# A change to a kernel

A Trainium2 kernel in raw Bass for eight cores. Each change is traced through the code before it is run; then its result is given, and at the end why.

## The reference

~~~python
import math
import jax, jax.numpy as jnp
from jax import lax
import numpy as np
D_MODEL = 1024
BATCH = 16
SEQ = 2048
DEPTH = 1
MIX_WIDTH = D_MODEL
ATTN_WIDTH = D_MODEL // 2
SGU_WIDTH = MIX_WIDTH - ATTN_WIDTH
HEAD_DIM = 64
N_HEADS = ATTN_WIDTH // HEAD_DIM
N_KV = 2
GQ = N_HEADS // N_KV
KV_WIDTH = N_KV * HEAD_DIM
WINDOW = 128
BLK = 128
SGU_GROUPS = 8
SGU_GROUP_DIM = SGU_WIDTH // SGU_GROUPS
CHUNK = 128
D_FF = ((8 * D_MODEL // 3) + 127) // 128 * 128
CONV_WIDTH = 3
PLE_DIM = 256
IN_WIDTH = ATTN_WIDTH + 2 * KV_WIDTH + 2 * SGU_WIDTH
RMS_EPS = 1e-6
LN_EPS = 1e-5
NEG_INF = -1e30
kernel_name = "hymba_style_swa_sgu_convffn_ple_encoder"
def rmsnorm(x, g):
    xf = x.astype(jnp.float32)
    y = xf * lax.rsqrt(jnp.mean(xf * xf, axis=-1, keepdims=True) + RMS_EPS)
    return (y * g.astype(jnp.float32)).astype(x.dtype)
def layernorm(x, g, b):
    xf = x.astype(jnp.float32)
    mu = jnp.mean(xf, axis=-1, keepdims=True)
    var = jnp.mean(jnp.square(xf - mu), axis=-1, keepdims=True)
    y = (xf - mu) * lax.rsqrt(var + LN_EPS)
    return (y * g.astype(jnp.float32) + b.astype(jnp.float32)).astype(x.dtype)
def alibi_slopes(n_heads):
    return jnp.exp2(-8.0 * jnp.arange(1, n_heads + 1, dtype=jnp.float32) / n_heads)
def band_blocks(t, nb):
    b = t.shape[0]
    tp = jnp.pad(t, ((0, 0), (BLK, BLK), (0, 0), (0, 0)))
    tp = tp.reshape(b, nb + 2, BLK, t.shape[2], t.shape[3])
    return jnp.concatenate([tp[:, :-2], tp[:, 1:-1], tp[:, 2:]], axis=2)
def windowed_gqa(q, k, v, sink):
    b, s = q.shape[0], q.shape[1]
    nb = s // BLK
    qb = q.reshape(b, nb, BLK, N_KV, GQ, HEAD_DIM)
    kb = band_blocks(k, nb)
    vb = band_blocks(v, nb)
    scores = jnp.einsum('bnqkgd,bnskd->bnkgqs', qb, kb).astype(jnp.float32)
    scores = scores * (HEAD_DIM ** -0.5)
    qi = jnp.arange(BLK)[:, None]
    kj = jnp.arange(3 * BLK)[None, :]
    dist = jnp.abs(qi + BLK - kj)
    key_pos = jnp.arange(nb)[:, None] * BLK - BLK + jnp.arange(3 * BLK)[None, :]
    valid = (dist <= WINDOW)[None] & ((key_pos >= 0) & (key_pos < s))[:, None, :]
    slopes = alibi_slopes(N_HEADS).reshape(N_KV, GQ)
    bias = -slopes[:, :, None, None] * dist.astype(jnp.float32)
    scores = jnp.where(valid[None, :, None, None], scores + bias[None, None], NEG_INF)
    sink_l = sink.astype(jnp.float32).reshape(N_KV, GQ)[None, None, :, :, None, None]
    m = jnp.maximum(jnp.max(scores, axis=-1, keepdims=True), sink_l)
    e = jnp.exp(scores - m)
    denom = jnp.sum(e, axis=-1, keepdims=True) + jnp.exp(sink_l - m)
    probs = (e / denom).astype(v.dtype)
    o = jnp.einsum('bnkgqs,bnskd->bnqkgd', probs, vb)
    return o.reshape(b, s, N_HEADS * HEAD_DIM)
def chunked_sgu(zu, zv, ln_g, ln_b, w_s, b_s):
    b, s = zu.shape[0], zu.shape[1]
    nc = s // CHUNK
    u = jax.nn.gelu(zu, approximate=True)
    vv = layernorm(jax.nn.gelu(zv, approximate=True), ln_g, ln_b)
    vv = vv.reshape(b, nc, CHUNK, SGU_GROUPS, SGU_GROUP_DIM)
    mixed = jnp.einsum('hts,bnshc->bnthc', w_s, vv) + b_s.T[None, None, :, :, None]
    return u * mixed.reshape(b, s, SGU_WIDTH)
def dwconv3_centred(h, w, bias):
    hp = jnp.pad(h, ((0, 0), (1, 1), (0, 0)))
    return hp[:, :-2] * w[0] + hp[:, 1:-1] * w[1] + hp[:, 2:] * w[2] + bias
def setup_inputs(seed: int = 0) -> dict:
    key = jax.random.key(seed)
    ks = jax.random.split(key, 24)
    f32 = jnp.float32
    nrm = lambda k, shape, scale: jax.random.normal(k, shape, f32) * scale
    gain = lambda k, shape: 1.0 + 0.02 * jax.random.normal(k, shape, f32)
    return {
        "x": jax.random.normal(ks[0], (BATCH, SEQ, D_MODEL), f32),
        "p": jax.random.normal(ks[1], (DEPTH, BATCH, SEQ, PLE_DIM), f32),
        "g_mix": gain(ks[2], (DEPTH, D_MODEL)),
        "w_in": nrm(ks[3], (DEPTH, D_MODEL, IN_WIDTH), D_MODEL ** -0.5),
        "attn_sink": nrm(ks[4], (DEPTH, N_HEADS), 0.5),
        "sgu_ln_g": gain(ks[5], (DEPTH, SGU_WIDTH)),
        "sgu_ln_b": nrm(ks[6], (DEPTH, SGU_WIDTH), 0.02),
        "sgu_w": nrm(ks[7], (DEPTH, SGU_GROUPS, CHUNK, CHUNK), CHUNK ** -0.5),
        "sgu_b": 1.0 + nrm(ks[8], (DEPTH, SGU_GROUPS, CHUNK), 0.02),
        "g_attn_out": gain(ks[9], (DEPTH, ATTN_WIDTH)),
        "g_sgu_out": gain(ks[10], (DEPTH, SGU_WIDTH)),
        "w_out": nrm(ks[11], (DEPTH, MIX_WIDTH, D_MODEL), MIX_WIDTH ** -0.5),
        "g_ffn": gain(ks[12], (DEPTH, D_MODEL)),
        "w_up": nrm(ks[13], (DEPTH, D_MODEL, 2 * D_FF), D_MODEL ** -0.5),
        "conv_w": nrm(ks[14], (DEPTH, CONV_WIDTH, D_FF), CONV_WIDTH ** -0.5),
        "conv_b": nrm(ks[15], (DEPTH, D_FF), 0.02),
        "w_down": nrm(ks[16], (DEPTH, D_FF, D_MODEL), D_FF ** -0.5),
        "g_ple": gain(ks[17], (DEPTH, D_MODEL)),
        "w_ple_gate": nrm(ks[18], (DEPTH, D_MODEL, D_MODEL), D_MODEL ** -0.5),
        "w_ple_proj": nrm(ks[19], (DEPTH, PLE_DIM, D_MODEL), PLE_DIM ** -0.5),
        "g_final": gain(ks[20], (D_MODEL,)),
    }
def reference(x, p, g_mix, w_in, attn_sink, sgu_ln_g, sgu_ln_b, sgu_w, sgu_b,
              g_attn_out, g_sgu_out, w_out, g_ffn, w_up, conv_w, conv_b, w_down,
              g_ple, w_ple_gate, w_ple_proj, g_final):
    b, s, _ = x.shape
    h = x
    splits = [ATTN_WIDTH, ATTN_WIDTH + KV_WIDTH, ATTN_WIDTH + 2 * KV_WIDTH,
              ATTN_WIDTH + 2 * KV_WIDTH + SGU_WIDTH]
    for i in range(DEPTH):
        a = rmsnorm(h, g_mix[i])
        z = a @ w_in[i]
        q, k, v, zu, zv = jnp.split(z, splits, axis=-1)
        q = q.reshape(b, s, N_HEADS, HEAD_DIM)
        k = k.reshape(b, s, N_KV, HEAD_DIM)
        v = v.reshape(b, s, N_KV, HEAD_DIM)
        attn_o = windowed_gqa(q, k, v, attn_sink[i])
        sgu_o = chunked_sgu(zu, zv, sgu_ln_g[i], sgu_ln_b[i], sgu_w[i], sgu_b[i])
        merged = jnp.concatenate([rmsnorm(attn_o, g_attn_out[i]),
                                  rmsnorm(sgu_o, g_sgu_out[i])], axis=-1)
        h = h + merged @ w_out[i]
        c = rmsnorm(h, g_ffn[i])
        gate, val = jnp.split(c @ w_up[i], 2, axis=-1)
        gate = dwconv3_centred(gate, conv_w[i], conv_b[i])
        h = h + (jax.nn.gelu(gate, approximate=True) * val) @ w_down[i]
        pg = jax.nn.sigmoid(rmsnorm(h, g_ple[i]) @ w_ple_gate[i])
        h = h + (p[i] @ w_ple_proj[i]) * pg
    return rmsnorm(h, g_final)
~~~

## The kernel

This version passes the check below. Parts that the changes do not touch are left out, as marked.

~~~python
import numpy as np
import concourse.bass as bass
import concourse.mybir as mybir
from concourse.bass_utils import run_bass_kernel_spmd
dt = mybir.dt
AF = mybir.ActivationFunctionType
ALU = mybir.AluOpType
F32, BF16 = dt.float32, dt.bfloat16
ESZ = {dt.float32: 4, dt.bfloat16: 2, dt.uint8: 1, dt.int32: 4, dt.uint32: 4,
       dt.float16: 2, dt.uint16: 2, dt.int16: 2}
GRAN = 64
SCRATCH = 4096
SB_BYTES = 219 * 1024
NLANE = 8
class Op:
    __slots__ = ("src", "idx", "issuer", "emit", "waits", "signals", "clock", "inc", "what")
class Sched:
# ... lines 18 to 38 left out
        self.psum = nc.alloc_psum_tensor("ps", [128, 8, 512], dt.float32)
        self.ps_rr = 0
        self.n_waits = 0
    def sb_view(self, off, shape, dtype):
        n = int(np.prod(shape))
        nb = n * ESZ[dtype]
        assert off % ESZ[dtype] == 0 and off + nb <= SB_BYTES, (off, nb)
        v = self.big[:, off:off + nb].bitcast(dtype)
        if len(shape) == 2:
            v = v.rearrange("p (a b) -> p a b", a=shape[0])
        elif len(shape) == 3:
            v = v.rearrange("p (a b c) -> p a b c", a=shape[0], b=shape[1])
        return v
    def ps_pair(self):
        b = 2 * (self.ps_rr % 4)
        self.ps_rr += 1
        return b
    def ps_bank(self, b, dtype=dt.float32):
# ... lines 57 to 76 left out
    def _record(self, src, issuer, emit, reads, writes, inc, deps=(), what=None):
        op = Op()
        op.src, op.issuer, op.emit, op.inc = src, issuer, emit, inc
# ... lines 80 to 84 left out
        wg = [self._granules(ap) for ap in writes]
        wg = wg + [g for g in rg if g[0]]
        rg = [g for g in rg if not g[0]]
        for (ps, a, b) in rg:
            np.maximum(need, self.sbW[a:b].max(axis=0), out=need)
        for (ps, a, b) in wg:
# ... lines 91 to 103 left out
        for s in np.nonzero(need > know)[0]:
# ... lines 105 to 107 left out
            waits.append((sname, int(need[s])))
# ... lines 109 to 114 left out
        for (ps, a, b) in rg:
            self.sbR[a:b, si] = op.idx
        for (ps, a, b) in wg:
# ... lines 118 to 126 left out
    def dma(self, q, out, in_, after=(), deps=(), **kw):
        lane = self.lanes[q][self.lane_rr[q] % NLANE]
        self.lane_rr[q] += 1
        reads = ([in_] if "DRam" not in type(in_.tensor).__name__ else []) + list(after)
        writes = [out] if "DRam" not in type(out.tensor).__name__ else []
        op = self._record(lane, q, lambda e: e.dma_start(out=out, in_=in_, **kw), reads, writes, 16, deps=deps, what=("dma", (out, in_), {}))
        op.signals = True
        return op
    def emit_all(self, final_wait_ops=()):
# ... lines 136 to 147 left out
        with ExitStack() as st:
            sems = {s: st.enter_context(nc.semaphore(f"s_{s}")) for s in used}
            block = st.enter_context(nc.Block())
            def run(ename):
                def body(e):
                    for o in self.stream[ename]:
# ... lines 154 to 156 left out
                        if o.signals:
                            ins.then_inc(sems[o.src], o.inc)
                    if ename == "sp":
                        for o in final_wait_ops:
                            e.wait_ge(sems[o.src], cnt[o.src][o.idx])
# ... lines 162 to 167 left out
class Ring:
    def __init__(self, views):
        self.v = views
        self.i = 0
    def next(self):
        r = self.v[self.i % len(self.v)]
        self.i += 1
        return r
D = 1024
SEQ = 2048
NSEQ = 2
NTOK = NSEQ * SEQ
NBLK = NTOK // 128
NPAIR = NBLK // 2
SB = SEQ // 128
DFF = 2816
NFC = 22
PW = 256
UPG = [(0, 4), (4, 4), (8, 4), (12, 4), (16, 3), (19, 3)]
RMS_EPS = 1e-6
LN_EPS = 1e-5
CK, CV, CZ = 512, 640, 768
WIN_COLS = 1792
def build_nc():
    nc = bass.Bass("TRN2", target_bir_lowering=False, dynamic_dma_scratch_size=SCRATCH)
# ... lines 193 to 206 stand in the diff
    ind_d = din("ind16", [16, 512])
    wsT_d = din("wsT", [128, 8 * 128])
    dtab_d = din("dtab", [128, 3 * 128])
    ident_d = din("ident", [128, 128])
    sink_d = din("sink", [8])
    lng_d = din("lng", [512])
    lnb_d = din("lnb", [512])
# ... lines 214 to 220 stand in the diff
        return S.op(eng, lambda e: getattr(e, fname)(*args, **kw), reads=r, writes=w, what=(fname, args, kw))
    def alloc(shape, dtype, align=64):
        n = int(np.prod(shape)) * ESZ[dtype]
        off = (top[0] + align - 1) // align * align
        top[0] = off + n
        assert top[0] <= SB_BYTES, f"SBUF overflow {top[0]}"
        return S.sb_view(off, shape, dtype)
    W_OFF = 0
    U_OFF = 45056
    Y_OFF = U_OFF + 19 * 4096
    G_OFF = U_OFF + 22 * 4096
    C_OFF = G_OFF + 20480
    wina = S.sb_view(W_OFF, [8, CZ], BF16)
    winb = S.sb_view(W_OFF + 8 * CZ * 2, [8, 1024], BF16)
    wout = S.sb_view(W_OFF + 8 * WIN_COLS * 2, [8, D], BF16)
    dn = S.sb_view(W_OFF, [NFC, D], BF16)
    upgs, upvs = [], []
    for (c0, G) in UPG:
        o = U_OFF + c0 * 4096
        upgs.append(S.sb_view(o, [8, G * 128], BF16))
        upvs.append(S.sb_view(o + 8 * G * 128 * 2, [8, G * 128], BF16))
    wg = S.sb_view(G_OFF, [8, D], BF16)
    wp = S.sb_view(G_OFF + 16384, [2, D], BF16)
    top[0] = C_OFF
    ident = alloc([128], BF16)
    gvec = alloc([32], F32)
    convp = alloc([NFC, 4], F32)
    nhalf = alloc([16], F32)
# ... lines 249 to 289 stand in the diff
        I("pool", "tensor_tensor", dst, t, nhalf[:, 0:k], ALU.pow, r=[t, nhalf], w=[dst])
    def ps(b, k=1):
        return S.psum[:, b:b + k, :].rearrange("p a b -> p (a b)")
    def scale_rows(wv, gcol):
# ... lines 294 to 335 stand in the diff
        pend.append((count[0] + k, fn))
    def flush(limit):
        while True:
            due = [p for p in pend if p[0] <= limit]
            if not due:
                return
            for p in due:
                pend.remove(p)
                p[1]()
    def job(fn, *a):
        flush(count[0])
# ... lines 347 to 369 stand in the diff
    for va in va_r:
        I("dve", "memset", va[:, :, :, 64:65], 1.0, w=[va])
    I("act", "activation", expsink[:, :], sinkb[:, :], AF.Exp, r=[sinkb], w=[expsink])
    for j in range(3):
# ... lines 374 to 400 stand in the diff
        b = S.ps_pair()
        pk, pv = ps(b), ps(b + 1)
        xT = xT_r[i % 2]
# ... lines 404 to 410 stand in the diff
            ts = slice(bb * 128, (bb + 1) * 128)
# ... lines 412 to 418 stand in the diff
              rs[:, bb:bb + 1], None, ALU.mult, r=[pv, rs], w=[va[:, bb, :, :]])
    qslot = {}
    def Q(i, half):
        if half == 0:
            qslot[i] = S.ps_pair()
        b = qslot[i]
        pq = ps(b + half)
        xT = xT_r[i % 2]
        for cc in range(2):
            c = 2 * half + cc
            for k in range(8):
                I("pe", "matmul", pq[:, cc * PW:(cc + 1) * PW], wina[:, k, c * 128:(c + 1) * 128], xT[:, k, :], start=(k == 0), stop=(k == 7),
                  r=[wina[:, k, c * 128:(c + 1) * 128], xT[:, k, :]], w=[pq])
# ... lines 432 to 465 stand in the diff
            g, c = h // 4, h % 4
# ... lines 467 to 474 stand in the diff
        den, rden = st[:, 0:8], st[:, 8:16]
        den4 = den.rearrange("p (g h) -> p g h", g=2)
# ... lines 477 to 487 stand in the diff
        st = stat_ring.next()
        def sq():
            I("act", "activation", dst[:, :], src[:, :], AF.Square, accum_out=st[:, 0:1], r=[src], w=[st[:, 0:1], dst])
            pool_rstd(st[:, 1:2], st[:, 0:1], 512, RMS_EPS)
            I("pool", "tensor_scalar", dst[:, :], src[:, :], st[:, 1:2], 1.0, ALU.mult, ALU.mult, r=[src, st[:, 1:2]], w=[dst])
        later(2, sq)
    gv_of, nn_of = {}, {}
    def UVZ(n):
        i, bb = n // 2, n % 2
        b = S.ps_pair()
        xT, ts = xblk(i, bb)
        for half in range(2):
            c0 = half * 512
            for k in range(8):
                I("pe", "matmul", ps(b + half), xT[:, k, ts], winb[:, k, c0:c0 + 512], start=(k == 0), stop=(k == 7),
                  r=[xT[:, k, ts], winb[:, k, c0:c0 + 512]], w=[ps(b + half)])
        gvu = gvu_r.next()
        gv_of[n] = gvu
        rs = rsx_r[i % 4][:, bb:bb + 1]
        I("act", "activation", gvu[:, :], ps(b, 2), AF.Gelu_apprx_tanh, scale=rs, r=[ps(b, 2), rs], w=[gvu])
        st = stat_ring.next()
# ... lines 509 to 515 stand in the diff
            I("dve", "bn_stats", bst, gv, r=[gv], w=[bst])
            I("dve", "bn_aggr", mv, bst, r=[bst], w=[mv])
            pool_rstd(rln, mv[:, 1:2], 1, LN_EPS)
            I("dve", "scalar_tensor_tensor", t2[:, :], gv, mv[:, 0:1], lng_bc[:, :], ALU.subtract, ALU.mult,
              r=[gv, mv, lng_bc], w=[t2])
        def bfn():
            I("dve", "scalar_tensor_tensor", nn[:, :], t2[:, :], rln, lnb_bc[:, :], ALU.mult, ALU.add,
              r=[t2, rln, lnb_bc], w=[nn])
        later(1, a)
        later(2 if bb == 0 else 4, bfn)
    def MIX(n):
        i, bb = n // 2, n % 2
        psb = ps(S.ps_pair())
        nn = nn_of.pop(n)
        for hh in range(8):
            cs = slice(hh * 64, (hh + 1) * 64)
            I("pe", "matmul", psb[:, cs], wsT[:, hh, :], nn[:, cs], start=(hh == 0), stop=False, skip_group_check=True,
              r=[wsT[:, hh, :], nn[:, cs]], w=[psb])
# ... lines 534 to 540 stand in the diff
    def transp(src, dst, b, c0):
        pb = ps(b).bitcast(BF16)
        for c in range(len(src)):
            s = src[c]
            I("pe", "transpose", pb[:, (c0 + c) * 128:(c0 + c + 1) * 128], s, ident[:, :], r=[s, ident], w=[ps(b)])
        return pb
    def T(n):
        b = S.ps_pair()
        aos, sgs = aos_of.pop(n), sgs_r[n % 2]
        src = [aos[:, c * 128:(c + 1) * 128] for c in range(4)] + [sgs[:, c * 128:(c + 1) * 128] for c in range(4)]
        pb = transp(src, None, b, 0)
        mT = mT_r.next()
        mT_of[n] = mT
        I("dve", "tensor_copy", mT[:, :, :], pb.rearrange("p (c t) -> p c t", c=8), r=[ps(b)], w=[mT])
    st_of = {}
    def OUT(n):
        b = S.ps_pair()
        mT = mT_of.pop(n)
        for half in range(2):
            hs = slice(half * 512, (half + 1) * 512)
# ... lines 561 to 582 stand in the diff
    def norm_to(src, dst, dstw):
        st = stat_ring.next()
        I("act", "activation", dst[:, :], src[:, :], AF.Square, accum_out=st[:, 0:1], r=[src], w=[st[:, 0:1], dst])
        pool_rstd(st[:, 1:2], st[:, 0:1], D, RMS_EPS)
        I("pool", "tensor_scalar", dst[:, :], src[:, :], st[:, 1:2], 1.0, ALU.mult, ALU.mult, r=[src, st[:, 1:2]], w=[dst])
    def prepA(b):
        hA = hA_r.next()
        S.dma("sp", hA[:, :], h_d[b * 128:(b + 1) * 128, :], deps=[st_of[b]])
        cb = cb_r.next()
        cb_of[b] = cb
        later(2, lambda: norm_to(hA, cb, None))
    def prepT(b):
        w, bb = b // 2, b % 2
        cb = cb_of.pop(b)
        p = S.ps_pair()
        pb = transp([cb[:, c * 128:(c + 1) * 128] for c in range(8)], None, p, 0)
        cT = cT_r[w % 2]
        o = 1 + bb * 128
        I("act", "activation", cT[:, :, o:o + 128], pb.rearrange("p (c t) -> p c t", c=8), AF.Copy, r=[ps(p)], w=[cT[:, :, o:o + 128]])
        oth = cT_r[(w + 1) % 2]
        if bb == 0:
            if w % WPS == 0:
                I("dve", "memset", cT[:, :, 0:1], 0.0, w=[cT[:, :, 0:1]])
            else:
                I("dve", "tensor_copy", cT[:, :, 0:1], oth[:, :, PW:PW + 1], r=[oth[:, :, PW:PW + 1]], w=[cT[:, :, 0:1]])
                I("dve", "tensor_copy", oth[:, :, PW + 1:PW + 2], cT[:, :, 1:2], r=[cT[:, :, 1:2]], w=[oth[:, :, PW + 1:PW + 2]])
        elif w % WPS == WPS - 1:
            I("dve", "memset", cT[:, :, PW + 1:PW + 2], 0.0, w=[cT[:, :, PW + 1:PW + 2]])
    tail_u = [None]
    def U(w, ci):
        gi = max(g for g in range(6) if UPG[g][0] <= ci)
# ... lines 614 to 643 left out
    def load_hR(b):
        assert len(live) < 4
        live.append(b)
        hR = hR_r.next()
        hR_of[b] = hR
        S.dma("sp", hR[:, :], h_d[b * 128:(b + 1) * 128, :], deps=[st_of[b]])
    def DN(b, half):
        bb = b % 2
        if half == 0:
            dslot[b] = S.ps_pair()
        p = dslot[b]
        hs = slice(half * 512, (half + 1) * 512)
        for ci in range(NFC):
            u = uT[:, ci, bb * 128:(bb + 1) * 128]
            I("pe", "matmul", ps(p + half), u, dn[:, ci, hs], start=(ci == 0), stop=(ci == NFC - 1),
              r=[u, dn[:, ci, hs]], w=[ps(p + half)])
        if half == 1:
            hR = hR_of[b]
# ... lines 662 to 669 stand in the diff
        norm_to(hR_of[b], db, None)
    def TD(b):
        db = db_of.pop(b)
        p = S.ps_pair()
        pb = transp([db[:, c * 128:(c + 1) * 128] for c in range(8)], None, p, 0)
        dT = dT_r.next()
        dT_of[b] = dT
        I("dve", "tensor_copy", dT[:, :, :], pb.rearrange("p (c t) -> p c t", c=8), r=[ps(p)], w=[dT])
    out_stores = []
    def P3(b):
        w, bb = b // 2, b % 2
        dT = dT_of.pop(b)
        pT = pT_r[w % 2]
# ... lines 683 to 696 left out
        I("act", "activation", sg[:, :], ps(p, 2), AF.Tanh, scale=0.5, r=[ps(p, 2)], w=[sg])
        I("dve", "scalar_tensor_tensor", sg[:, :], sg[:, :], 1.0, ps(q, 2), ALU.add, ALU.mult, r=[sg, ps(q, 2)], w=[sg])
        I("dve", "scalar_tensor_tensor", hR[:, :], sg[:, :], 0.5, hR[:, :], ALU.mult, ALU.add, r=[sg, hR], w=[hR])
        st = stat_ring.next()
        def sq():
            jk = sg[:, 0:D // 2].bitcast(BF16)
            I("act", "activation", jk, hR[:, :], AF.Square, accum_out=st[:, 0:1], r=[hR], w=[st[:, 0:1], jk])
            pool_rstd(st[:, 1:2], st[:, 0:1], D, RMS_EPS)
        def fin():
            I("dve", "scalar_tensor_tensor", hR[:, :], hR[:, :], st[:, 1:2], gfin_bc[:, :], ALU.mult, ALU.mult,
              r=[hR, st[:, 1:2], gfin_bc], w=[hR])
            out_stores.append(S.dma("sp", out_d[b * 128:(b + 1) * 128, :], hR[:, :]))
# ... lines 709 to 826 stand in the diff
_NC_CACHE = {}
def _host_layout(inp):
    f = np.float32
    w_in = np.asarray(inp["w_in"][0], f)
# ... lines 831 to 837 stand in the diff
    gvec = np.ascontiguousarray(np.concatenate([pk(inp["g_mix"][0]), pk(inp["g_ffn"][0]), pk(inp["g_ple"][0]), pk(g_mrg)], axis=1))
    cw = np.concatenate([np.asarray(inp["conv_w"][0], f), np.asarray(inp["conv_b"][0], f)[None]], axis=0)
    convp = np.ascontiguousarray(cw.reshape(4, NFC, 128).transpose(2, 1, 0).reshape(128, NFC * 4))
    bs8 = np.ascontiguousarray(np.asarray(inp["sgu_b"][0], f))
    ind16 = np.ascontiguousarray(np.tile(np.kron(np.eye(8, dtype=f), np.ones((1, 64), f)), (2, 1)))
    wsT = np.ascontiguousarray(np.asarray(inp["sgu_w"][0], f).transpose(2, 0, 1).reshape(128, 8 * 128))
    s_ = np.arange(128)[:, None, None]
    j_ = np.arange(3)[None, :, None]
    q_ = np.arange(128)[None, None, :]
# ... lines 847 to 858 stand in the diff
        "lng": np.ascontiguousarray(inp["sgu_ln_g"][0], dtype=f),
        "lnb": np.ascontiguousarray(inp["sgu_ln_b"][0], dtype=f),
        "gfin": np.ascontiguousarray(inp["g_final"], dtype=f),
    }
def kernel(**inputs):
    x = np.asarray(inputs["x"], np.float32)
    p = np.asarray(inputs["p"], np.float32)[0]
    common = _host_layout(inputs)
    if "nc" not in _NC_CACHE:
        _NC_CACHE["nc"] = build_nc()
    nc = _NC_CACHE["nc"]
    in_maps = []
    for c in range(8):
# ... lines 872 to 879 stand in the diff
~~~

## The check

Each version is built for the chip and then run in the instruction-level simulator with its race detector on. The run must end, and the outputs must be finite and agree with the reference within bounds. A version can fail by a data race, a semaphore race, a deadlock, NaN or inf, wrong values, a read of memory that it has not written, or a refusal by the build. The simulator fills memory that was never written with NaN and refuses most reads of bytes that still belong to an earlier tile.

## Change 1, to the kernel above

~~~diff
--- before.py
+++ after.py
@@ -193,14 +193,15 @@
     def din(name, shape):
         return nc.dram_tensor(name, list(shape), F32, kind="ExternalInput").ap()
     x_d = din("x", [NTOK, D])
-    xT_d = din("xT", [NSEQ, D, SEQ])
-    pT_d = din("pT", [NSEQ, 256, SEQ])
-    win_d = din("w_in_r", [D, WIN_COLS])
-    wout_d = din("w_out", [D, D])
-    wup_d = din("w_up", [D, 2 * DFF])
-    wdn_d = din("w_down", [DFF, D])
-    wpg_d = din("w_pg", [D, D])
-    wpp_d = din("w_pp", [256, D])
+    xT_d = din("xT", [NPAIR, 128, 8 * PW])
+    pT_d = din("pT", [NPAIR, 128, 2 * PW])
+    wina_d = din("w_in_a", [128, 8 * CZ])
+    winb_d = din("w_in_b", [128, 8 * 1024])
+    wout_d = din("w_out", [128, 8 * D])
+    wup_d = din("w_up", [128, 16 * DFF])
+    wdn_d = din("w_down", [128, NFC * D])
+    wpg_d = din("w_pg", [128, 8 * D])
+    wpp_d = din("w_pp", [128, 2 * D])
     gvec_d = din("gvec", [128, 32])
     convp_d = din("convp", [128, NFC * 4])
     bs8_d = din("bs8", [8, 128])
@@ -214,7 +215,6 @@
     gfin_d = din("gfin", [D])
     out_d = nc.dram_tensor("out", [NTOK, D], F32, kind="ExternalOutput").ap()
     h_d = nc.dram_tensor("hmid", [NTOK, D], F32, kind="Internal").ap()
-    rs_d = nc.dram_tensor("rsx", [NTOK, 1], F32, kind="Internal").ap()
     S = Sched(nc)
     top = [0]
     def I(eng, fname, *args, r=(), w=(), **kw):
@@ -249,41 +249,44 @@
     stat_ring = Ring([alloc([16], F32) for _ in range(24)])
     X_OFF = top[0]
     g_mix, g_ffn, g_ple, g_mrg = gvec[:, 0:8], gvec[:, 8:16], gvec[:, 16:24], gvec[:, 24:32]
-    xs_r = Ring([alloc([D], F32) for _ in range(2)])
+    x_r = [alloc([D], F32) for _ in range(8)]
     xT_r = [alloc([8, PW], BF16) for _ in range(2)]
-    rsb_r = [alloc([PW], F32) for _ in range(3)]
+    top[0] += 64
+    qT_r = [alloc([4, PW], BF16)]
+    junk = alloc([D], BF16)
+    R_OFF = top[0]
+    rsb_r = [alloc([PW], F32) for _ in range(2)]
+    expb = alloc([3, D], BF16)
+    qT_r.append(alloc([4, PW], BF16))
+    kz_r = [alloc([2, PW], BF16) for _ in range(2)]
+    va_r = [alloc([2, 2, 65], BF16) for _ in range(2)]
+    aos_r = [alloc([512], BF16) for _ in range(2)]
+    sgs_r = [alloc([512], BF16)]
+    mT_r = Ring([alloc([8, 128], BF16) for _ in range(2)])
     rsx_r = [alloc([4], F32) for _ in range(4)]
-    junk = alloc([D], BF16)
-    expb = alloc([3, D], BF16)
-    expsink = alloc([8], F32)
-    sinkb = alloc([8], F32)
-    qT_r = [alloc([4, PW], BF16) for _ in range(2)]
-    kz_r = [alloc([2, PW], BF16) for _ in range(3)]
-    va_r = [alloc([2, 2, 65], BF16) for _ in range(3)]
-    ao_r = Ring([alloc([512], F32) for _ in range(2)])
-    aos_r = Ring([alloc([512], BF16) for _ in range(2)])
-    sgs_r = [alloc([512], BF16) for _ in range(2)]
-    mT_r = Ring([alloc([8, 128], BF16) for _ in range(2)])
-    xr_r = Ring([alloc([D], F32) for _ in range(2)])
-    E_OFF = top[0]
-    E_r = Ring([alloc([3, D], BF16) for _ in range(1)])
     X_END = top[0]
     top[0] = Y_OFF
     gvu_r = Ring([alloc([D], F32) for _ in range(2)])
-    t2_r = Ring([alloc([512], F32) for _ in range(1)])
+    t2 = alloc([512], F32)
     nn_r = Ring([alloc([512], BF16) for _ in range(2)])
-    sgo_r = Ring([alloc([512], F32) for _ in range(2)])
+    sgo = alloc([512], F32)
+    ao = sgo
     wsT = alloc([8, 128], BF16)
     lng_bc = alloc([512], F32)
     lnb_bc = alloc([512], F32)
     bs2x = alloc([128], BF16)
     ind16 = alloc([512], BF16)
-    E_r.v.append(alloc([3, D], BF16))
-    assert top[0] <= C_OFF, top[0]
-    dtab = S.sb_view(E_OFF, [3, 128], F32)
-    bsf = S.sb_view(E_OFF + 1536, [128], F32)
-    bsd = S.sb_view(E_OFF + 2048, [128], F32)
-    bslo = S.sb_view(E_OFF + 2560, [128], BF16)
+    ones = alloc([128], BF16)
+    E_r = Ring([alloc([D], BF16) for _ in range(4)])
+    dg = alloc([4, 128], BF16)
+    rsh_r = [alloc([2], BF16) for _ in range(2)]
+    rsl_r = [alloc([2], F32) for _ in range(2)]
+    expsink = alloc([8], F32)
+    sinkb = alloc([8], F32)
+    sgs_r.append(alloc([512], BF16))
+    assert top[0] <= C_OFF, top[0] - C_OFF
+    dtab = E_r.v[0].bitcast(F32)[:, 0:384].rearrange("p (j q) -> p j q", j=3)
+    bsf, bsd, bslo = E_r.v[1].bitcast(F32)[:, 0:128], E_r.v[1].bitcast(F32)[:, 128:256], E_r.v[2][:, 0:128]
     def pool_rstd(dst, ss, n, eps, k=1):
         t = stat_ring.next()[:, 0:k]
         I("pool", "tensor_scalar", t, ss, 1.0 / n, eps, ALU.mult, ALU.add, r=[ss], w=[t])
@@ -294,42 +297,33 @@
         I("dve", "tensor_scalar", wv, wv, gcol, None, ALU.mult, r=[wv, gcol], w=[wv])
     def wdma(dst, src):
         S.dma("pool", dst, src)
-    def kp(src):
-        return src.rearrange("(k p) n -> p k n", p=128)
-    def load_xs(b):
-        xs = xs_r.next()
-        S.dma("sp", xs[:, :], x_d[b * 128:(b + 1) * 128, :])
-        return xs
+    def wk(dst, src, k0, k1, n):
+        wdma(dst[:, k0:k1, :], src[:, k0 * n:k1 * n].rearrange("p (k n) -> p k n", n=n))
+    def load_x(n):
+        S.dma("sp", x_r[n % 8][:, :], x_d[n * 128:(n + 1) * 128, :])
     def load_xT(i):
-        s, t0 = (2 * i) // SB, ((2 * i) % SB) * 128
-        wdma(xT_r[i % 2][:, :, :], kp(xT_d[s, :, t0:t0 + PW]))
-    xss_of = {}
+        wdma(xT_r[i % 2][:, :, :], xT_d[i].rearrange("p (k t) -> p k t", k=8))
     def stats_x(i):
-        xss_of[i] = [load_xs(2 * i + bb) for bb in range(2)]
-    def stats_y(i):
-        xss = xss_of.pop(i)
-        rsx = rsx_r[i % 4]
+        rsx, rsh, rsl = rsx_r[i % 4], rsh_r[i % 2], rsl_r[i % 2]
         st = stat_ring.next()
         for bb in range(2):
-            xs = xss[bb]
+            xs = x_r[(2 * i + bb) % 8]
             ss = st[:, bb:bb + 1]
             I("act", "activation", junk[:, :], xs[:, :], AF.Square, accum_out=ss, r=[xs], w=[ss, junk])
         pool_rstd(rsx[:, 0:2], st[:, 0:2], D, RMS_EPS, 2)
+        I("pool", "tensor_copy", rsh[:, :], rsx[:, 0:2], r=[rsx], w=[rsh])
+        I("pool", "tensor_tensor", rsl[:, :], rsx[:, 0:2], rsh[:, :], ALU.subtract, r=[rsx, rsh], w=[rsl])
         I("pool", "tensor_scalar", rsx[:, 2:4], rsx[:, 0:2], 0.125, 1.0, ALU.mult, ALU.mult, r=[rsx[:, 0:2]], w=[rsx[:, 2:4]])
-        later(3, lambda: stats_z(i))
-    def stats_z(i):
-        rsx = rsx_r[i % 4]
-        ops = []
         for bb in range(2):
-            b = 2 * i + bb
-            ops.append(S.dma("sp", rs_d[b * 128:(b + 1) * 128, :], rsx[:, bb:bb + 1]))
-        src = rs_d[2 * i * 128:2 * i * 128 + PW, :].rearrange("t o -> (t o)").partition_broadcast(128)
-        S.dma("sp", rsb_r[i % 3][:, :], src, deps=ops)
-    xr_of = {}
-    def load_xr(n):
-        xr = xr_r.next()
-        xr_of[n] = xr
-        S.dma("sp", xr[:, :], x_d[n * 128:(n + 1) * 128, :])
+            I("pool", "tensor_scalar", dg[:, bb, :], ident[:, :], rsx[:, bb:bb + 1], 1.0, ALU.mult, ALU.mult, r=[ident, rsx], w=[dg[:, bb, :]])
+            I("pool", "tensor_scalar", dg[:, 2 + bb, :], ident[:, :], rsl[:, bb:bb + 1], 1.0, ALU.mult, ALU.mult, r=[ident, rsl], w=[dg[:, 2 + bb, :]])
+    def RB(i):
+        b = S.ps_pair()
+        for hl in range(2):
+            I("pe", "matmul", ps(b)[:, 0:PW], ones[:, :], dg[:, 2 * hl:2 * hl + 2, :].rearrange("p a b -> p (a b)"),
+              start=(hl == 0), stop=(hl == 1), r=[ones, dg[:, 2 * hl:2 * hl + 2, :]], w=[ps(b)])
+        rsb = rsb_r[i % 2]
+        I("dve", "tensor_copy", rsb[:, :], ps(b)[:, 0:PW], r=[ps(b)], w=[rsb])
     pend = []
     count = [0]
     def later(k, fn):
@@ -347,23 +341,23 @@
         fn(*a)
         count[0] += 1
     I("pool", "memset", nhalf[:, :], -0.5, w=[nhalf])
+    I("pool", "memset", ones[:, :], 1.0, w=[ones])
+    for n in range(2):
+        load_x(n)
+    S.dma("sp", gvec[:, :], gvec_d)
+    wdma(ident[:, :], ident_d)
     load_xT(0)
-    for kk in range(0, 8, 4):
-        wdma(wina[:, kk:kk + 4, :], kp(win_d[kk * 128:(kk + 4) * 128, 0:CZ]))
-    for kk in range(0, 8, 4):
-        wdma(winb[:, kk:kk + 4, :], kp(win_d[kk * 128:(kk + 4) * 128, CZ:WIN_COLS]))
-    S.dma("sp", gvec[:, :], gvec_d)
-    stats_x(0)
+    for k in range(0, 8, 4):
+        wk(wina, wina_d, k, k + 4, CZ)
     S.dma("sp", sinkb[:, :], sink_d.partition_broadcast(128))
-    S.dma("sp", dtab[:, :, :], dtab_d.rearrange("p (j q) -> p j q", j=3))
+    S.dma("sp", dtab, dtab_d.rearrange("p (j q) -> p j q", j=3))
     S.dma("sp", bsf[0:8, :], bs8_d)
     S.dma("sp", bsf[8:16, :], bs8_d)
+    for n in range(2, 4):
+        load_x(n)
     S.dma("sp", lng_bc[:, :], lng_d.partition_broadcast(128))
     S.dma("sp", lnb_bc[:, :], lnb_d.partition_broadcast(128))
-    stats_y(0)
-    pend.pop()
-    stats_z(0)
-    stats_x(1)
+    S.dma("sp", convp[:, :, :], convp_d.rearrange("p (c f) -> p c f", f=4))
     for kz in kz_r:
         I("dve", "memset", kz[64:128, 0, :], 0.0, w=[kz[:, 0, :]])
         I("dve", "memset", kz[0:64, 1, :], 0.0, w=[kz[:, 1, :]])
@@ -374,27 +368,27 @@
         for h in range(8):
             dst = expb[:, j, h * 128:(h + 1) * 128]
             I("act", "activation", dst, dtab[:, j, :], AF.Exp, scale=-(2.0 ** (-(h + 1))), r=[dtab[:, j, :]], w=[dst])
+    stats_x(0)
+    for k in range(0, 8, 4):
+        wk(winb, winb_d, k, k + 4, 1024)
+    load_xT(1)
+    wdma(wsT[:, :, :], wsT_d.rearrange("p (h t) -> p h t", h=8))
+    wdma(ind16[0:16, :], ind_d)
+    wk(wout, wout_d, 0, 8, D)
+    for k in range(8):
+        scale_rows(wina[:, k, :], g_mix[:, k:k + 1])
     I("dve", "tensor_copy", bs2x[0:16, :], bsf[0:16, :], r=[bsf], w=[bs2x])
     I("dve", "tensor_tensor", bsd[0:16, :], bsf[0:16, :], bs2x[0:16, :], ALU.subtract, r=[bsf, bs2x], w=[bsd])
     I("dve", "tensor_copy", bslo[0:16, :], bsd[0:16, :], r=[bsd], w=[bslo])
     S.dma("sp", bs2x[8:16, :], bslo[8:16, :])
-    for k in range(8):
-        scale_rows(wina[:, k, :], g_mix[:, k:k + 1])
-    load_xT(1)
-    wdma(wsT[:, :, :], wsT_d.rearrange("p (h t) -> p h t", h=8))
-    wdma(ind16[0:16, :], ind_d)
-    wdma(ident[:, :], ident_d)
-    for kk in range(0, 8, 4):
-        wdma(wout[:, kk:kk + 4, :], kp(wout_d[kk * 128:(kk + 4) * 128, :]))
-    S.dma("sp", convp[:, :, :], convp_d.rearrange("p (c f) -> p c f", f=4))
     def up_load(gi, part):
         c0, G = UPG[gi]
         dst = (upgs, upvs)[part][gi]
-        o = part * DFF + c0 * 128
-        wdma(dst[:, :, :], kp(wup_d[:, o:o + G * 128]))
+        o = c0 * 2048 + part * G * 1024
+        wdma(dst[:, :, :], wup_d[:, o:o + G * 1024].rearrange("p (k n) -> p k n", k=8))
     def up_scale(gi, part, k):
         dst = (upgs, upvs)[part][gi]
-        scale_rows(dst[:, k, :], g_ffn[:, k:k + 1])
+        I("pool", "tensor_scalar", dst[:, k, :], dst[:, k, :], g_ffn[:, k:k + 1], 1.0, ALU.mult, ALU.mult, r=[dst[:, k, :], g_ffn], w=[dst[:, k, :]])
     def xblk(i, bb):
         return xT_r[i % 2], slice(bb * 128, (bb + 1) * 128)
     def KV(i):
@@ -404,7 +398,7 @@
         for k in range(8):
             I("pe", "matmul", pk[:, 0:PW], wina[:, k, CK:CK + 128], xT[:, k, :], start=(k == 0), stop=(k == 7),
               r=[wina[:, k, CK:CK + 128], xT[:, k, :]], w=[pk])
-        kz = kz_r[i % 3]
+        kz = kz_r[i % 2]
         I("act", "activation", kz[0:64, 0, :], pk[0:64, 0:PW], AF.Copy, r=[pk], w=[kz[:, 0, :]])
         I("act", "activation", kz[64:128, 1, :], pk[64:128, 0:PW], AF.Copy, r=[pk], w=[kz[:, 1, :]])
         for bb in range(2):
@@ -412,7 +406,7 @@
             for k in range(8):
                 I("pe", "matmul", pv[:, ts], xT[:, k, ts], wina[:, k, CV:CV + 128], start=(k == 0), stop=(k == 7),
                   r=[wina[:, k, CV:CV + 128], xT[:, k, ts]], w=[pv])
-        va = va_r[i % 3]
+        va = va_r[i % 2]
         rs = rsx_r[i % 4]
         for bb in range(2):
             I("dve", "tensor_scalar", va[:, bb, :, 0:64], pv[:, bb * 128:(bb + 1) * 128].rearrange("p (g d) -> p g d", g=2),
@@ -432,34 +426,32 @@
         if half == 1:
             pqq = ps(b, 2).rearrange("p (c t) -> p c t", c=4)
             qT = qT_r[i % 2]
-            rsb = rsb_r[i % 3]
+            rsb = rsb_r[i % 2]
             I("dve", "tensor_tensor", qT[:, :, :], pqq, rsb[:, :].unsqueeze(1).to_broadcast([128, 4, PW]), ALU.mult,
               r=[ps(b, 2), rsb], w=[qT])
     Ebuf = {}
     def js_of(n):
         return [j for j in range(3) if n // SB == (n - 1 + j) // SB]
     def SC(n, j):
-        if n not in Ebuf:
-            Ebuf[n] = E_r.next()
         if j not in js_of(n):
             return
-        E = Ebuf[n]
+        E = E_r.next()
+        Ebuf[n, j] = E
         kb = n - 1 + j
         b = S.ps_pair()
         qT = qT_r[(n // 2) % 2]
-        kz = kz_r[(kb // 2) % 3]
+        kz = kz_r[(kb // 2) % 2]
         qs = slice((n % 2) * 128, (n % 2) * 128 + 128)
         ks = slice((kb % 2) * 128, (kb % 2) * 128 + 128)
         for g in range(2):
             I("pe", "matmul", ps(b + g), kz[:, g, ks], qT[:, :, qs], start=True, stop=True,
               r=[kz[:, g, ks], qT[:, :, qs]], w=[ps(b + g)])
         rs8 = rsx_r[(kb // 2) % 4][:, 2 + kb % 2:3 + kb % 2]
-        I("act", "activation", E[:, j, :], ps(b, 2), AF.Exp, scale=rs8, r=[ps(b, 2), rs8], w=[E[:, j, :]])
-        later(1, lambda: I("dve", "tensor_tensor", E[:, j, :], E[:, j, :], expb[:, j, :], ALU.mult,
-                           r=[E[:, j, :], expb[:, j, :]], w=[E[:, j, :]]))
+        I("act", "activation", E[:, :], ps(b, 2), AF.Exp, scale=rs8, r=[ps(b, 2), rs8], w=[E])
+        later(1, lambda: I("dve", "tensor_tensor", E[:, :], E[:, :], expb[:, j, :], ALU.mult,
+                           r=[E, expb[:, j, :]], w=[E]))
     aos_of = {}
     def PV(n):
-        E = Ebuf.pop(n)
         b = S.ps_pair()
         js = js_of(n)
         for h in range(8):
@@ -467,8 +459,8 @@
             o = ps(b + g)[:, c * 65:(c + 1) * 65]
             for j in js:
                 kb = n - 1 + j
-                va = va_r[(kb // 2) % 3][:, kb % 2, g, :]
-                e = E[:, j, h * 128:(h + 1) * 128]
+                va = va_r[(kb // 2) % 2][:, kb % 2, g, :]
+                e = Ebuf[n, j][:, h * 128:(h + 1) * 128]
                 I("pe", "matmul", o, e, va, start=(j == js[0]), stop=(j == js[-1]), r=[e, va], w=[o])
         pd = S.psum[:, b:b + 2, 0:260].rearrange("p g (h d) -> p g h d", d=65)
         st = stat_ring.next()
@@ -477,11 +469,10 @@
         I("dve", "tensor_tensor", den4, pd[:, :, :, 64], expsink[:, :].rearrange("p (g h) -> p g h", g=2), ALU.add,
           r=[ps(b, 2), expsink], w=[den])
         I("dve", "reciprocal", rden, den, r=[den], w=[rden])
-        ao = ao_r.next()
         I("dve", "tensor_tensor", ao[:, :].rearrange("p (g h d) -> p g h d", g=2, h=4), pd[:, :, :, 0:64],
           rden.rearrange("p (g h) -> p g h", g=2).unsqueeze(3).to_broadcast([128, 2, 4, 64]), ALU.mult,
           r=[ps(b, 2), rden], w=[ao])
-        aos = aos_r.next()
+        aos = aos_r[n % 2]
         aos_of[n] = aos
         rms_scale(ao, aos)
     def rms_scale(src, dst):
@@ -509,7 +500,6 @@
         st2 = stat_ring.next()
         bst, mv, rln = st[:, 0:6], st[:, 8:10], st2[:, 0:1]
         gv = gvu[:, 0:512]
-        t2 = t2_r.next()
         nn = nn_r.next()
         nn_of[n] = nn
         def a():
@@ -534,7 +524,6 @@
         I("pe", "matmul", psb[:, :], bs2x[0:16, :], ind16[0:16, :], start=False, stop=True, skip_group_check=True,
           r=[bs2x, ind16], w=[psb])
         gvu = gv_of.pop(n)
-        sgo = sgo_r.next()
         I("dve", "tensor_tensor", sgo[:, :], psb, gvu[:, 512:1024], ALU.mult, r=[psb, gvu], w=[sgo])
         rms_scale(sgo, sgs_r[n % 2])
     mT_of = {}
@@ -561,22 +550,30 @@
             for k in range(8):
                 I("pe", "matmul", ps(b + half), mT[:, k, :], wout[:, k, hs], start=(k == 0), stop=(k == 7),
                   r=[mT[:, k, :], wout[:, k, hs]], w=[ps(b + half)])
-        xr = xr_of.pop(n)
+        xr = x_r[n % 8]
         I("dve", "tensor_tensor", xr[:, :], ps(b, 2), xr[:, :], ALU.add, r=[ps(b, 2), xr], w=[xr])
-        st_of[n] = S.dma("sp", h_d[n * 128:(n + 1) * 128, :], xr[:, :])
+        def store():
+            st_of[n] = S.dma("sp", h_d[n * 128:(n + 1) * 128, :], xr[:, :])
+        later(2, store)
+        if n + 8 < NBLK:
+            later(6, lambda: load_x(n + 8))
     top[0] = X_OFF
     hA_r = Ring([alloc([D], F32) for _ in range(2)])
+    cb_r = Ring([alloc([D], BF16) for _ in range(2)])
+    uT = alloc([NFC, PW], BF16)
+    pT_r = [alloc([2, PW], BF16)]
+    top[0] = X_OFF + 6 * 4096
+    gfin_bc = alloc([D], F32)
+    sg = alloc([D], F32)
     cT_r = [alloc([8, PW + 2], BF16) for _ in range(2)]
-    cb_r = Ring([alloc([D], BF16) for _ in range(2)])
-    gfin_bc = alloc([D], F32)
+    top[0] = X_OFF + 8 * 4096 + 2 * 4096 + 64
     t1_r = Ring([alloc([PW], F32) for _ in range(2)])
     ge_r = Ring([alloc([PW], BF16) for _ in range(2)])
-    uT = alloc([NFC, PW], BF16)
+    pT_r.append(alloc([2, PW], BF16))
+    top[0] = R_OFF
+    hR_r = Ring([alloc([D], F32) for _ in range(4)])
     db_r = Ring([alloc([D], BF16) for _ in range(1)])
     dT_r = Ring([alloc([8, 128], BF16) for _ in range(1)])
-    pT_r = [alloc([2, PW], BF16) for _ in range(2)]
-    sg = alloc([D], F32)
-    hR_r = Ring([alloc([D], F32) for _ in range(4)])
     NW = NTOK // PW
     WPS = SEQ // PW
     cb_of = {}
@@ -662,8 +659,7 @@
             I("dve", "tensor_tensor", hR[:, :], ps(p, 2), hR[:, :], ALU.add, r=[ps(p, 2), hR], w=[hR])
     db_of, dT_of = {}, {}
     def load_pT(w):
-        s, t0 = w // WPS, (w % WPS) * PW
-        wdma(pT_r[w % 2][:, :, :], kp(pT_d[s, :, t0:t0 + PW]))
+        wdma(pT_r[w % 2][:, :, :], pT_d[w].rearrange("p (k t) -> p k t", k=2))
     def p3A(b):
         db = db_r.next()
         db_of[b] = db
@@ -709,118 +705,105 @@
             live.remove(b)
         later(1, sq)
         later(3, fin)
-    fill = []
-    for gi in range(5):
-        for part in range(2):
-            fill.append(lambda gi=gi, part=part: up_load(gi, part))
+    fill = [lambda gi=gi, part=part: up_load(gi, part) for gi in range(5) for part in range(2)]
     sc_fill = [lambda gi=gi, part=part, k=k: up_scale(gi, part, k) for gi in range(5) for part in range(2) for k in range(8)]
-    load_xr(0)
-    load_xr(1)
-    ready = [0]
+    loaded = [0]
     def ok(n):
         return 0 <= n < NBLK
+    def dn_load(c0, c1):
+        wk(dn, wdn_d, c0, c1, D)
     for i in range(NPAIR + 2):
         new = i < NPAIR
         a, b = 2 * i - 1, 2 * i
-        order = [(SC, a, 0), (KV, i), (MIX, b - 2), (T, a - 2), (SC, a, 1), (Q, i, 0), (Q, i, 1), (SC, a, 2), (OUT, a - 2),
-                 (MIX, b - 1), (SC, b, 0), (PV, a), (T, b - 2), (UVZ, b), (SC, b, 1), (OUT, b - 2), (SC, b, 2),
-                 (UVZ, b + 1), (PV, b)]
+        order = [(SC, a, 0), (RB, i), (KV, i), (MIX, b - 2), (SC, a, 1), (T, a - 2), (Q, i, 0), (Q, i, 1), (SC, a, 2),
+                 (MIX, b - 1), (T, b - 2), (OUT, a - 2), (SC, b, 0), (PV, a), (SC, b, 1), (OUT, b - 2), (SC, b, 2),
+                 (UVZ, b), (PV, b), (UVZ, b + 1)]
+        if i == NPAIR:
+            order = [(SC, a, 0), (prepT, 0), (MIX, b - 2), (SC, a, 1), (T, a - 2), (prepT, 1), (MIX, b - 1), (PV, a), (OUT, a - 2),
+                     (T, b - 2), (prepT, 2), (prepT, 3), (OUT, b - 2)]
+        if i == NPAIR + 1:
+            order = [(U, 0, 0), (T, a - 2), (U, 0, 1), (OUT, a - 2)]
         m = 0
         for jb in order:
-            if not (new if jb[0] in (KV, Q) else ok(jb[1])):
+            if not (new if jb[0] in (KV, Q, RB) else jb[0] in (U, prepT) or ok(jb[1])):
                 continue
             job(*jb)
             m += 1
-            if jb[0] is KV and i == 0:
+            if i == 0 and jb[0] is KV:
                 for k in range(8):
                     scale_rows(winb[:, k, :], g_mix[:, k:k + 1])
-            if jb[0] is OUT and ok(jb[1] + 2):
-                later(2, lambda n=jb[1] + 2: load_xr(n))
-            if m % 3 == 1 and len(sc_fill) > 8 * (10 - ready[0]):
+            if m == 9 and i + 1 < NPAIR:
+                stats_x(i + 1)
+            if m % 3 == 1 and 8 * loaded[0] + len(sc_fill) > 80:
                 sc_fill.pop(0)()
         if i == 0:
-            stats_y(1)
-            stats_x(2)
+            for n in range(4, 8):
+                load_x(n)
             for k in range(8):
                 scale_rows(wout[:, k, :], g_mrg[:, k:k + 1])
         if i + 2 < NPAIR:
             load_xT(i + 2)
-            later(4, lambda i=i: stats_y(i + 2))
-        if i + 3 < NPAIR:
-            later(5, lambda i=i: stats_x(i + 3))
-        ready[0] = 10 - len(fill)
-        if fill:
+        loaded[0] = 10 - len(fill)
+        if fill and i > 0:
             fill.pop(0)()
+        if i == NPAIR - 3:
+            later(8, lambda: prepA(0))
+        if i == NPAIR - 2:
+            later(10, lambda: prepA(1))
         if i == NPAIR - 1:
-            for c in ((0, 7), (7, 14)):
-                wdma(dn[:, c[0]:c[1], :], wdn_d[c[0] * 128:c[1] * 128, :].rearrange("(c p) n -> p c n", p=128))
+            dn_load(0, 7)
+            dn_load(7, 14)
+            later(4, lambda: prepA(2))
+            later(8, lambda: prepA(3))
         if i == NPAIR:
-            for b in range(2):
-                prepA(b)
+            for part in range(2):
+                up_load(5, part)
+            S.dma("sp", gfin_bc[:, :], gfin_d.partition_broadcast(128))
     while sc_fill:
         sc_fill.pop(0)()
-    flush(1 << 30)
-    for part in range(2):
-        up_load(5, part)
-    wdma(dn[:, 14:22, :], wdn_d[14 * 128:22 * 128, :].rearrange("(c p) n -> p c n", p=128))
-    for kk in range(0, 8, 4):
-        wdma(wg[:, kk:kk + 4, :], kp(wpg_d[kk * 128:(kk + 4) * 128, :]))
-    wdma(wp[:, :, :], kp(wpp_d))
-    S.dma("sp", gfin_bc[:, :], gfin_d.partition_broadcast(128))
-    for b in range(2):
-        prepT(b)
-    for b in range(2, 4):
-        prepA(b)
-    flush(1 << 30)
-    for b in range(2, 4):
-        prepT(b)
+    later(3, lambda: dn_load(14, 22))
+    later(4, lambda: wk(wg, wpg_d, 0, 8, D))
+    later(4, lambda: wk(wp, wpp_d, 0, 2, D))
     late = [lambda part=part, k=k: up_scale(5, part, k) for part in range(2) for k in range(8)]
     late2 = [lambda k=k: scale_rows(wg[:, k, :], g_ple[:, k:k + 1]) for k in range(8)]
-    for w in range(NW + 1):
-        up = w < NW
-        if up:
-            for ci in range(NFC):
-                if ci == 4:
-                    for b in (2 * w, 2 * w + 1):
-                        load_hR(b)
-                    load_pT(w)
-                if ci == 3 and w >= 1:
-                    p3A(2 * w - 2)
-                if ci in (6, 12) and 2 * (w + 2) < NBLK:
-                    prepA(2 * (w + 2) + (ci == 12))
-                job(U, w, ci)
-                if w == 0 and 10 <= ci < 18:
-                    late.pop(0)()
-                    late.pop(0)()
-                if w == 1 and 6 <= ci < 14:
-                    late2.pop(0)()
+    for w in range(NW):
+        for ci in range(2 if w == 0 else 0, NFC):
+            if ci == 4:
+                for b in (2 * w, 2 * w + 1):
+                    load_hR(b)
+                load_pT(w)
+            if ci == 3 and w >= 1:
+                p3A(2 * w - 2)
+            if ci in (6, 12) and 2 * (w + 2) < NBLK:
+                prepA(2 * (w + 2) + (ci == 12))
+            job(U, w, ci)
+            if w == 0 and 8 <= ci < 16:
+                late.pop(0)()
+                late.pop(0)()
+            if w == 1 and 6 <= ci < 14:
+                late2.pop(0)()
+        last = w == NW - 1
         seqs = []
         if w >= 1:
             seqs.append((TD, 2 * w - 2))
-        if up:
-            seqs.append((DN, 2 * w, 0))
-        if w + 2 < NW:
+        seqs.append((DN, 2 * w, 0))
+        if not last and w + 2 < NW:
             seqs.append((prepT, 2 * (w + 2)))
-        if up:
-            seqs.append((DN, 2 * w, 1))
-        if w >= 1:
-            seqs.append((P3, 2 * w - 2))
-            seqs.append((TD, 2 * w - 1))
-        if up:
-            seqs.append((DN, 2 * w + 1, 0))
+        seqs.append((DN, 2 * w, 1))
+        if w >= 1 and not last:
+            seqs += [(P3, 2 * w - 2), (TD, 2 * w - 1)]
+        seqs.append((DN, 2 * w + 1, 0))
         if w + 2 < NW:
             seqs.append((prepT, 2 * (w + 2) + 1))
-        if up:
-            seqs.append((DN, 2 * w + 1, 1))
-        if w >= 1:
+        seqs.append((DN, 2 * w + 1, 1))
+        if last:
+            seqs += [(P3, 2 * w - 2), (TD, 2 * w - 1), (P3, 2 * w - 1), (TD, 2 * w), (P3, 2 * w), (TD, 2 * w + 1), (P3, 2 * w + 1)]
+        elif w >= 1:
             seqs.append((P3, 2 * w - 1))
         for jb in seqs:
             job(*jb)
-            if jb[0] is TD and jb[1] % 2 == 0:
+            if jb[0] is TD and jb[1] + 1 < NBLK and (jb[1] % 2 == 0 or last):
                 p3A(jb[1] + 1)
-        if w == NW - 1:
-            p3A(2 * w)
-            flush(1 << 30)
     flush(1 << 30)
     S.emit_all(out_stores)
     return nc
@@ -831,7 +814,17 @@
     q, k, v = w_in[:, 0:512], w_in[:, 512:640], w_in[:, 640:768]
     zu, zv = w_in[:, 768:1280], w_in[:, 1280:1792]
     q4 = q.reshape(D, 2, 4, 64).transpose(0, 2, 1, 3).reshape(D, 512)
-    w_in_r = np.ascontiguousarray(np.concatenate([q4, k, v, zv, zu], axis=1))
+    w_in_a = np.concatenate([q4, k, v], axis=1)
+    w_in_b = np.concatenate([zv, zu], axis=1)
+    def kp(w):
+        w = np.asarray(w, f)
+        return np.ascontiguousarray(w.reshape(-1, 128, w.shape[1]).transpose(1, 0, 2).reshape(128, -1))
+    w_up = np.asarray(inp["w_up"][0], f)
+    ups = []
+    for (c0, G) in UPG:
+        for part in range(2):
+            o = part * DFF + c0 * 128
+            ups.append(kp(w_up[:, o:o + G * 128]))
     def pk(vec):
         return np.asarray(vec, f).reshape(8, 128).T
     g_mrg = np.concatenate([np.asarray(inp["g_attn_out"][0], f), np.asarray(inp["g_sgu_out"][0], f)])
@@ -847,12 +840,9 @@
     dist = np.abs(q_ + 128 - (j_ * 128 + s_)).astype(f)
     dtab = np.ascontiguousarray(np.where(dist <= 128, dist, f(1e6)).astype(f).reshape(128, 384))
     return {
-        "w_in_r": w_in_r,
-        "w_out": np.ascontiguousarray(inp["w_out"][0], dtype=f),
-        "w_up": np.ascontiguousarray(inp["w_up"][0], dtype=f),
-        "w_down": np.ascontiguousarray(inp["w_down"][0], dtype=f),
-        "w_pg": np.ascontiguousarray(inp["w_ple_gate"][0], dtype=f),
-        "w_pp": np.ascontiguousarray(inp["w_ple_proj"][0], dtype=f),
+        "w_in_a": kp(w_in_a), "w_in_b": kp(w_in_b), "w_out": kp(inp["w_out"][0]),
+        "w_up": np.ascontiguousarray(np.concatenate(ups, axis=1)),
+        "w_down": kp(inp["w_down"][0]), "w_pg": kp(inp["w_ple_gate"][0]), "w_pp": kp(inp["w_ple_proj"][0]),
         "gvec": gvec, "convp": convp, "bs8": bs8, "ind16": ind16, "wsT": wsT, "dtab": dtab,
         "ident": np.eye(128, dtype=f),
         "sink": np.ascontiguousarray(inp["attn_sink"][0], dtype=f),
@@ -872,8 +862,8 @@
         m = dict(common)
         xc = x[2 * c:2 * c + 2]
         m["x"] = np.ascontiguousarray(xc.reshape(NTOK, D))
-        m["xT"] = np.ascontiguousarray(xc.transpose(0, 2, 1))
-        m["pT"] = np.ascontiguousarray(p[2 * c:2 * c + 2].transpose(0, 2, 1))
+        m["xT"] = np.ascontiguousarray(xc.reshape(NPAIR, PW, 8, 128).transpose(0, 3, 2, 1).reshape(NPAIR, 128, 8 * PW))
+        m["pT"] = np.ascontiguousarray(p[2 * c:2 * c + 2].reshape(NPAIR, PW, 2, 128).transpose(0, 3, 2, 1).reshape(NPAIR, 128, 2 * PW))
         in_maps.append(m)
     res = run_bass_kernel_spmd(nc, in_maps, core_ids=list(range(8)))
     return np.concatenate([r["out"].reshape(NSEQ, SEQ, D) for r in res.results], axis=0).astype(np.float32)
~~~

### Trace

1. The diff in order.
- Inputs are re-laid as [128, …]; `rs_d` goes.
- `xs_r`, `xr_r` become `x_r` (8 slots of 4096 bytes). `kz_r`, `va_r`, `rsb_r` drop to 2. `E_r` becomes 4 slots of [D]. `t2` and `sgo` become single, and `ao = sgo`.
- `dtab`, `bsf`, `bsd`, `bslo` move into `E_r` slots.
- `stats_x` builds `dg`; `RB` broadcasts it through the PE.
- Prologue loads are reordered; `up_scale` goes to pool.
- Indices in KV, Q, SC, PV change; `OUT` reads `x_r[n % 8]`, stores by `later(2, …)` and reloads by `later(6, …)`.
- Second-phase buffers are laid from `X_OFF` and `R_OFF`.
- The main loop has new orders for i = 16 and 17, and `prepA` is pulled forward.
- The tail and the host layouts change.

2. Ring depth of `kz_r`, `va_r`. At i, `KV` writes slot i%2. `SC` and `PV` of a = 2i-1 and b = 2i touch key blocks 2i-2 to 2i+1, which are pairs i-1 and i. Slot i%2 held pair i-2, whose last reader was `PV(b)` of i-1. Two slots suffice, because `PV(2i-2)` is issued before `KV(i)`.

3. `E_r` with four slots. In a middle trip a0, a1, a2, b0 take four consecutive slots, `PV(a)` reads the first three, b1 and b2 take the first two, and `PV(b)` reads b0, b1, b2. Each multiply is `later(1, …)`, run by the next job's `flush`. No slot is rewritten before its reader.

4. Space in the Y region: C_OFF − Y_OFF = 3·4096 + 20480 = 32768 bytes. Through `ind16` the sum is 21760; `ones` gives 22016, `E_r` 30208, `dg` 31232, `rsh_r` 31360, `rsl_r` 31488, the two [8] vectors 31616, and `sgs_r` 32640. The assert holds.

5. `RB`: `dg` holds the diagonal of the bf16 high parts (the product rounds to bf16) and the low parts. `ones` is memset and `ident` loaded before `stats_x(0)`. Matmul `ones.T @ dg` yields rs per column. The group starts and stops in one bank. At i = 0, ten jobs run, so `m == 9` calls `stats_x(1)` on `x_r[2..3]`, loaded in the prologue.

6. Is the shared `sgo`/`ao` safe with `later(2, sq)`? In the steady order `MIX(b-1)` is job 10, its `sq` runs at the start of job 12, and `PV(a)` is job 14. At i = 16 the order puts `(MIX, b - 1), (PV, a)` adjacent. `MIX(31)` at count c queues `sq` for c+2; `PV(31)` at c+1 writes `ao`, the same bytes. The SGU square then reads attention output, so `sgs` for block 31 is finite and wrong. That is one fault.

7. Second-phase overlays. From `top[0] = X_OFF`, `hA_r` covers `x_r[0]` and `x_r[1]`, the two `cb_r` slots of 2048 bytes cover `x_r[2]`, and `uT` begins at `x_r[3]`. `gfin_bc` is at X_OFF + 6·4096, which is `x_r[6]`; `sg` is `x_r[7]`. Does `prepA(0)` come after the x blocks there are finished?

8. NBLK = 32, NPAIR = 16. `if i == NPAIR - 3: later(8, lambda: prepA(0))` stands at the end of i = 13, so it is due at the ninth job of i = 14. All twenty jobs of i = 14 run, so that is `(SC, a, 2)`. `hA` takes `x_r[0]`: block 24 went through `OUT(24)` at job 16 of i = 13, its store at job 18, so that half closes.

9. `prepA` queues `norm_to(hA, cb, None)` by `later(2, …)`, due at job 11 of i = 14. `cb` is the first 2048 bytes of `x_r[2]`, the home of block 26 (26 % 8 = 2). `OUT(26)` is `(OUT, b - 2)` with b = 28, job 16 of i = 14, still to come. So `norm_to` overwrites the residual x of block 26, columns 0 to 511, five jobs before it is read.

10. `OUT(26)` then writes `xr` over all 4096 bytes of `x_r[2]`: `tensor_tensor, xr[:, :], ps(b, 2), xr[:, :], ALU.add`. That destroys `cb` of block 0. Is `cb` refilled before `prepT(0)`? `prepA(1)` is due at job 11 of i = 15 and takes the other ring slot; `prepA(2)` is due at job 5 of i = 16. `prepT(0)` is job 2 of i = 16. Nothing refills slot 0.

11. Would the scheduler object? `_record` derives waits from byte granules in program order, so every one of these accesses is ordered. It orders the overwrites faithfully, and no race is visible; the bytes were written, so no uninitialised read appears either.

12. What does `prepT(0)` transpose? It reads 1024 bf16 values per partition that are the bits of 512 fp32 sums. Every even bf16 element is the low 16 bits of an fp32 sum, effectively arbitrary mantissa bits. An all-ones bf16 exponent occurs about once in 256, so of 128·512 = 65536 low halves some 256 are NaN or inf. These go through `transp` into PSUM and by `AF.Copy` into `cT`, which feeds the U matmuls of window 0. A contraction that meets NaN or inf gives a non-finite sum, which carries through to the token's output row.

13. `gfin_bc` at the end of i = 16: `OUT(30)` is the last job of i = 16 and its store waits until the second job of i = 17, but the `gfin_bc` DMA into `x_r[6]` is issued first. Block 30 of `h_d` receives the final gain instead of h. That is finite and also wrong.

14. Remaining places. `dn_load(0, 7)` and `dn_load(7, 14)` end at byte 28672, exactly where `wout` begins, and `wina`, `winb` are done by then. The host `kp` places row k·128+p at [p, k·n], matching `wk`. `up_load` offset c0·2048 + part·G·1024 matches the `ups` order.

15. Weighing. The overlay faults follow from program order and hold on every schedule. Steps 6, 9 and 13 corrupt finitely, in blocks 31, 26 and 30. Step 12 puts arbitrary bit patterns into a bf16 operand and makes block 0 non-finite. NaN or inf along the way should be what is reported first; wrong values are the fallback.

Verdict before the run: it produces NaN or inf (chance of passing: 3 in 100).

### Result

The version produced NaN or inf.

~~~text
NonfiniteError: ps has 219 nan elements, 0.167083740234375%
~~~

## Trying a fix

Steps 9, 10 and 12 found this: 219 is 0.167083740234375% of 131072, the 128 × 1024 values `prepT(0)` leaves in `ps`. Delaying `prepA(0)` protects `x_r[2]`. Steps 6 and 13 name further faults mended here; `cT_r[1]`, ending at X_OFF + 41056, also overlaps `t1_r` by 32 bytes.

~~~diff
--- before.py
+++ after.py
@@ -252,5 +252,5 @@
     x_r = [alloc([D], F32) for _ in range(8)]
     xT_r = [alloc([8, PW], BF16) for _ in range(2)]
-    top[0] += 64
+    top[0] += 128
     qT_r = [alloc([4, PW], BF16)]
     junk = alloc([D], BF16)
@@ -567,5 +567,5 @@
     sg = alloc([D], F32)
     cT_r = [alloc([8, PW + 2], BF16) for _ in range(2)]
-    top[0] = X_OFF + 8 * 4096 + 2 * 4096 + 64
+    top[0] = X_OFF + 8 * 4096 + 2 * 4096 + 128
     t1_r = Ring([alloc([PW], F32) for _ in range(2)])
     ge_r = Ring([alloc([PW], BF16) for _ in range(2)])
@@ -720,5 +720,5 @@
                  (UVZ, b), (PV, b), (UVZ, b + 1)]
         if i == NPAIR:
-            order = [(SC, a, 0), (prepT, 0), (MIX, b - 2), (SC, a, 1), (T, a - 2), (prepT, 1), (MIX, b - 1), (PV, a), (OUT, a - 2),
+            order = [(SC, a, 0), (prepT, 0), (MIX, b - 2), (SC, a, 1), (T, a - 2), (prepT, 1), (MIX, b - 1), (OUT, a - 2), (PV, a),
                      (T, b - 2), (prepT, 2), (prepT, 3), (OUT, b - 2)]
         if i == NPAIR + 1:
@@ -748,5 +748,5 @@
             fill.pop(0)()
         if i == NPAIR - 3:
-            later(8, lambda: prepA(0))
+            later(16, lambda: prepA(0))
         if i == NPAIR - 2:
             later(10, lambda: prepA(1))
@@ -759,5 +759,5 @@
             for part in range(2):
                 up_load(5, part)
-            S.dma("sp", gfin_bc[:, :], gfin_d.partition_broadcast(128))
+            later(2, lambda: S.dma("sp", gfin_bc[:, :], gfin_d.partition_broadcast(128)))
     while sc_fill:
         sc_fill.pop(0)()
~~~

At i = 14 block 26 is stored at job 18 and `cb` is written at job 19. The SGU square precedes `PV(31)`, and block 30 is stored before `gfin_bc` loads. Both 128-byte gaps put `t1_r` at X_OFF + 41088 and end `pT_r[1]` at `R_OFF`; the top becomes 224016 of 224256 bytes. A hidden lifetime fault in the left-out U or P3 lines is the remaining risk. Chance of passing: 88 in 100.

The patched version passed the check.

The pass bears out the five hunks together. None was run alone, and the patched version was not run on a chip. It cures the faults: each overlay is first written after the old tile's last use, and the square precedes the shared buffer's rewrite. It gives up part of the early start, with `prepA(0)` due eight jobs later, and spends 64 more bytes on the gap; the other early starts stay.

## Why change 1 failed

The deciding rule is in the code: `_record` orders byte accesses in program order, so an overlay must be issued after the old tile's last use. Before the change `prepA` began only after the jobs of i = 16, and `flush(1 << 30)` came before `gfin_bc` and `prepT(0)`.

The same rule decides the others. `ao_r` and `sgo_r` were separate rings, so a delayed square met no other writer. `cT_r`, `t1_r` and the rest came from consecutive `alloc` calls; a start set by hand must count the rounding to 64 that `alloc` adds between two tiles of 4128 bytes.

A chip would be harmed too: the ordered instructions overwrite the same bytes.

The trace in hindsight. Steps 9, 10 and 12 decided it.

Step 12's estimate of some 256 NaN or inf is of the same size as the 219 NaN reported; the message gives no count of infinities. The failing run stopped before the faults of steps 6 and 13 could show, and neither was run alone. The patched version has neither: it puts `(OUT, a - 2)` between `(MIX, b - 1)` and `(PV, a)`, and defers `gfin_bc` past block 30's store. Block 26's lost residual goes with the same delay of `prepA(0)`.

One fault was missed by the trace: `cT_r[1]` runs from 4160 to 8288 past X_OFF + 8·4096, while `t1_r` starts at 8192 + 64 = 8256. The patched version's 128 starts it at 8320. No run showed this fault by itself.

To carry over. When a change overlays next-phase buffers on a ring still in use and pulls next-phase jobs forward, list for each overlaid slot the job of its last old use and of its first new write. Also add up the aligned ends of neighbouring buffers.
